# Finer weight blocks for the third gate/up chunk of the first feed-forward stage, with its opening schedule on ScalarE, VectorE and TensorE reordered

A Trainium2 kernel in raw Bass, reviewed for correctness before it was run.

## The reference

~~~python
import jax, jax.numpy as jnp
from jax import lax
import numpy as np
D_MODEL = 1024
BATCH = 1
SEQ = 256
DEPTH = 2
ATT_HEADS = 4
D_ATT = D_MODEL // 2
ATT_DV = D_ATT // ATT_HEADS
ATT_DK = ATT_DV // 2
CC_CH = D_MODEL // 4
CC_GROUPS = 4
CC_K = 31
SC_CH = D_MODEL // 4
SC_K = 3
D_MIX = D_ATT + CC_CH + SC_CH
Q_COLS = ATT_HEADS * 2 * ATT_DK
K_COLS = ATT_HEADS * 2 * ATT_DK
V_COLS = ATT_HEADS * ATT_DV
CC_COLS = 2 * CC_CH
SC_COLS = 3 * SC_CH
D_IN = Q_COLS + K_COLS + V_COLS + CC_COLS + SC_COLS
D_FF = ((8 * D_MODEL // 3 + 255) // 256) * 256
MEM_LEN = 256
XA_HEADS = 4
XA_HD = D_MODEL // XA_HEADS
Q_BLOCK = 128
EPS = 1e-6
kernel_name = "hymba_style_diffattn_conformer_shortconv_hybrid"
def rms_norm(x, g):
    xf = x.astype(jnp.float32)
    y = xf * lax.rsqrt(jnp.mean(xf * xf, axis=-1, keepdims=True) + EPS)
    return (y * g.astype(jnp.float32)).astype(x.dtype)
def layer_norm(x, g, b):
    xf = x.astype(jnp.float32)
    mu = jnp.mean(xf, axis=-1, keepdims=True)
    var = jnp.mean(jnp.square(xf - mu), axis=-1, keepdims=True)
    y = (xf - mu) * lax.rsqrt(var + EPS)
    return (y * g.astype(jnp.float32) + b.astype(jnp.float32)).astype(x.dtype)
def swiglu(h, w_gate, w_up, w_down):
    return (jax.nn.silu(h @ w_gate) * (h @ w_up)) @ w_down
def causal_depthwise_conv(u, w):
    k_w, c = w.shape
    return lax.conv_general_dilated(
        u, w[:, None, :].astype(u.dtype), window_strides=(1,), padding=[(k_w - 1, 0)],
        dimension_numbers=("NWC", "WIO", "NWC"), feature_group_count=c)
def diff_attention(q, k, v, lam, slopes):
    b, t = q.shape[0], q.shape[1]
    n_blocks = t // Q_BLOCK
    kpos = jnp.arange(t)
    scale = ATT_DK ** -0.5
    def block(i):
        start = i * Q_BLOCK
        qb = lax.dynamic_slice_in_dim(q, start, Q_BLOCK, axis=1)
        s = jnp.einsum("bqhcd,bkhcd->bhcqk", qb, k).astype(jnp.float32) * scale
        dist = (start + jnp.arange(Q_BLOCK))[:, None] - kpos[None, :]
        bias = -slopes[:, None, None] * dist.astype(jnp.float32)[None]
        s = jnp.where((dist >= 0)[None, None, None], s + bias[None, :, None], -jnp.inf)
        p = jax.nn.softmax(s, axis=-1)
        a = p[:, :, 0] - lam * p[:, :, 1]
        return jnp.einsum("bhqk,bkhd->bqhd", a.astype(v.dtype), v)
    out = lax.map(block, jnp.arange(n_blocks))
    return jnp.moveaxis(out, 0, 1).reshape(b, t, ATT_HEADS, ATT_DV)
def setup_inputs(seed: int = 0) -> dict:
    key = jax.random.key(seed)
    ks = iter(jax.random.split(key, 40))
    def nrm(shape, scale):
        return jax.random.normal(next(ks), shape, jnp.float32) * scale
    def gain(shape):
        return 1.0 + nrm(shape, 0.02)
    L, D, F = DEPTH, D_MODEL, D_FF
    return {
        "x": nrm((BATCH, SEQ, D), 1.0),
        "mem": nrm((BATCH, MEM_LEN, D), 1.0),
        "ffn1_norm": gain((L, D)),
        "ffn1_w_gate": nrm((L, D, F), D ** -0.5),
        "ffn1_w_up": nrm((L, D, F), D ** -0.5),
        "ffn1_w_down": nrm((L, F, D), F ** -0.5),
        "mix_norm": gain((L, D)),
        "w_in": nrm((L, D, D_IN), D ** -0.5),
        "lam_q1": nrm((L, ATT_DK), 0.1),
        "lam_k1": nrm((L, ATT_DK), 0.1),
        "lam_q2": nrm((L, ATT_DK), 0.1),
        "lam_k2": nrm((L, ATT_DK), 0.1),
        "diff_subln": gain((L, ATT_DV)),
        "cc_dw": nrm((L, CC_K, CC_CH), CC_K ** -0.5),
        "cc_dw_b": nrm((L, CC_CH), 0.01),
        "cc_ln_g": gain((L, CC_CH)),
        "cc_ln_b": nrm((L, CC_CH), 0.01),
        "sc_dw": nrm((L, SC_K, SC_CH), SC_K ** -0.5),
        "w_out": nrm((L, D_MIX, D), D_MIX ** -0.5),
        "xa_norm": gain((L, D)),
        "mem_norm": gain((L, D)),
        "xa_wq": nrm((L, D, XA_HEADS * XA_HD), D ** -0.5),
        "xa_wkv": nrm((L, D, 2 * XA_HEADS * XA_HD), D ** -0.5),
        "xa_wo": nrm((L, XA_HEADS * XA_HD, D), D ** -0.5),
        "ffn2_norm": gain((L, D)),
        "ffn2_w_gate": nrm((L, D, F), D ** -0.5),
        "ffn2_w_up": nrm((L, D, F), D ** -0.5),
        "ffn2_w_down": nrm((L, F, D), F ** -0.5),
        "final_norm": gain((D,)),
    }
def reference(x, mem, ffn1_norm, ffn1_w_gate, ffn1_w_up, ffn1_w_down, mix_norm, w_in,
              lam_q1, lam_k1, lam_q2, lam_k2, diff_subln, cc_dw, cc_dw_b, cc_ln_g, cc_ln_b,
              sc_dw, w_out, xa_norm, mem_norm, xa_wq, xa_wkv, xa_wo, ffn2_norm, ffn2_w_gate,
              ffn2_w_up, ffn2_w_down, final_norm):
    b, t, _ = x.shape
    slopes = 2.0 ** (-8.0 * jnp.arange(1, ATT_HEADS + 1, dtype=jnp.float32) / ATT_HEADS)
    for l in range(DEPTH):
        x = x + 0.5 * swiglu(rms_norm(x, ffn1_norm[l]), ffn1_w_gate[l], ffn1_w_up[l], ffn1_w_down[l])
        z = rms_norm(x, mix_norm[l]) @ w_in[l]
        zq, zk, zv, zc, zs = jnp.split(
            z, np.cumsum([Q_COLS, K_COLS, V_COLS, CC_COLS])[:].tolist(), axis=-1)
        lam_init = 0.8 - 0.6 * float(np.exp(-0.3 * l))
        lam = (jnp.exp(jnp.sum(lam_q1[l].astype(jnp.float32) * lam_k1[l].astype(jnp.float32)))
               - jnp.exp(jnp.sum(lam_q2[l].astype(jnp.float32) * lam_k2[l].astype(jnp.float32)))
               + lam_init)
        q = zq.reshape(b, t, ATT_HEADS, 2, ATT_DK)
        k = zk.reshape(b, t, ATT_HEADS, 2, ATT_DK)
        v = zv.reshape(b, t, ATT_HEADS, ATT_DV)
        o_att = diff_attention(q, k, v, lam, slopes)
        o_att = (rms_norm(o_att, diff_subln[l]) * (1.0 - lam_init)).reshape(b, t, D_ATT)
        ca, cg = jnp.split(zc, 2, axis=-1)
        u = ca * jax.nn.sigmoid(cg)
        u = causal_depthwise_conv(u, cc_dw[l]) + cc_dw_b[l]
        o_cc = jax.nn.silu(layer_norm(u, cc_ln_g[l], cc_ln_b[l]))
        gb, gc, hs = jnp.split(zs, 3, axis=-1)
        o_sc = gb * causal_depthwise_conv(gc * hs, sc_dw[l])
        x = x + jnp.concatenate([o_att, o_cc, o_sc], axis=-1) @ w_out[l]
        hq = (rms_norm(x, xa_norm[l]) @ xa_wq[l]).reshape(b, t, XA_HEADS, XA_HD)
        kv = rms_norm(mem, mem_norm[l]) @ xa_wkv[l]
        mk, mv = jnp.split(kv.reshape(b, MEM_LEN, 2, XA_HEADS, XA_HD), 2, axis=2)
        mk, mv = mk[:, :, 0], mv[:, :, 0]
        s = jnp.einsum("bqhd,bmhd->bhqm", hq, mk).astype(jnp.float32) * (XA_HD ** -0.5)
        p = jax.nn.softmax(s, axis=-1).astype(mv.dtype)
        o = jnp.einsum("bhqm,bmhd->bqhd", p, mv).reshape(b, t, XA_HEADS * XA_HD)
        x = x + o @ xa_wo[l]
        x = x + 0.5 * swiglu(rms_norm(x, ffn2_norm[l]), ffn2_w_gate[l], ffn2_w_up[l], ffn2_w_down[l])
    return rms_norm(x, final_norm)
_drawn_inputs = setup_inputs
def setup_inputs(seed=0):
    import zlib
    import numpy as np
    out = dict(_drawn_inputs(seed))
    spreads = {}
    factors = {'ffn1_norm': 3.739,
     'lam_q1': 3.103,
     'lam_k2': 2.801,
     'diff_subln': 4.854,
     'cc_dw_b': 7.347,
     'cc_ln_g': 6.607,
     'cc_ln_b': 8.0,
     'xa_norm': 8.0,
     'mem_norm': 8.0,
     'ffn2_norm': 6.05,
     'final_norm': 2.745}
    for name, (base, spread) in spreads.items():
        noise = np.random.default_rng([zlib.crc32(name.encode()), seed]).standard_normal(out[name].shape)
        drawn = base * np.exp(spread * noise) if base else spread * noise
        out[name] = __import__('jax').numpy.asarray(drawn.astype(out[name].dtype))
    for name, factor in factors.items():
        out[name] = (out[name] * factor).astype(out[name].dtype)
    return out
~~~

## The kernel before

This version passed the check below.

Parts that the change does not touch are left out, as marked.

~~~python
from contextlib import ExitStack
import concourse.bass as bass
from concourse import mybir
F32 = mybir.dt.float32
F32R = mybir.dt.float32r
BF16 = mybir.dt.bfloat16
ALU = mybir.AluOpType
ACT = mybir.ActivationFunctionType
AX_X = mybir.AxisListType.X
P = 128
EPS = 1e-6
NORMS = ("ffn1_norm", "mix_norm", "xa_norm", "ffn2_norm", "mem_norm")
D, T, L, F = 1024, 256, 2, 2816
HEADS, DK, DV = 4, 64, 128
CC, KC, KS = 256, 31, 3
XH, XD = 4, 256
KD = D // P
TT = T // P
N = 512
CF = P
STEPS = F // CF
LAST = STEPS - 1
BLOCK = 2048
RING = 3 * BLOCK
LOADS = 12
SLOTS_H = 4
OUT_ORDER = (3, 2, 0, 1)
AHEAD = 0
PIECES = ((0, 4),)
FFN_BLOCKS = 3 * STEPS
MIDDLE = 11 + 8 + 4 + 4 + 4
NB = 2 * FFN_BLOCKS + MIDDLE
NIN, NKV, NOUT, NQ, NO = 13, 8, 4, 6, 4
def head_parts(q):
    return ((0, 1), (1, 2), (2, 4), (4, 6), (6, 8)) if q == 0 else ((0, 4), (4, 8))
def late_parts(l, f, c):
    return ((0, 4), (4, 8)) if (l, f) == (0, 0) and c in (2, 3) else ((0, 8),)
def layer_blocks(l):
    def ffn(f):
        stage = f"ffn{f + 1}"
        for ks in head_parts(4 * l + 3 * f):
            for c in range(2):
                yield (stage, ("gu", c) + ks), 256 * (ks[1] - ks[0])
        for c in range(2, STEPS):
            for ks in late_parts(l, f, c):
                yield (stage, ("gu", c) + ks), 256 * (ks[1] - ks[0])
            if c < STEPS - 2:
                yield (stage, ("down", c - 2)), D
        for c in range(STEPS - 4, STEPS - 2):
            yield (stage, ("down", c)), D
        yield (stage, ("last",)), 2 * D
    yield from ffn(0)
    for stage, n in (("in", NIN), ("kv", NKV), ("out", NOUT), ("q", NQ), ("o", NO)):
        for i in range(n):
            yield (stage, i), BLOCK // 2 if stage in ("in", "q") and i < 4 else BLOCK
    yield from ffn(1)
RING_BLOCKS = [((l,) + name, width) for l in range(L) for name, width in layer_blocks(l)]
INDEX = {name: i for i, (name, width) in enumerate(RING_BLOCKS)}
def ring_places():
    place, before, at = [], [], 0
    for i, (_, w) in enumerate(RING_BLOCKS):
        at = 0 if at + w > RING else at
        same = [j for j in range(i) if place[j] < at + w and at < place[j] + RING_BLOCKS[j][1]]
        place.append(at)
        before.append(max(same) + 1 if same else 0)
        at += w
    return place, before
PLACE, BEFORE = ring_places()
A_PAIR = (1, 0, 2, 3)
A_CC, A_SC, A_ATT = 0, 2, 4
C_GAIN = 0
C_SUB = C_GAIN + 8 * len(NORMS)
C_CCW = C_SUB + 1
C_CCB = C_CCW + 2 * KC
C_LNG = C_CCB + 2
C_LNB = C_LNG + 2
C_SCW = C_LNB + 2
C_LAM = C_SCW + 2 * KS
C_INIT = C_LAM + 4 * DK
C_REST = C_INIT + 1
NPAR = C_REST + 1
K_ID = 0
K_MEAN = K_ID + P
K_DIST = K_MEAN + P
NCONST = K_DIST + TT * T
MASKED = 1e38
class Signals:
    def __init__(self, sem, events):
        self.sem, self.order, self.n, self.next = sem, {e: i for i, e in enumerate(events)}, len(events), 0
        assert len(self.order) == self.n
    def one(self, event):
        assert self.order[event] == self.next % self.n, event
        self.next += 1
        return 1
    def at(self, layer, event):
        return layer * self.n + self.order[event] + 1
def hymba_kernel(nc, x_d, mem_d, memT_d, w_d, par_d, const_d, fin_d, out_d):
    ctx = ExitStack()
    with ctx:
        def sb(name, shape, dt=F32):
            return ctx.enter_context(nc.sbuf_tensor(name, shape, dt))
        def sem(name):
            return ctx.enter_context(nc.semaphore(name))
        def overlay(first, second):
            with nc.sbuf_tensor(*first) as early:
                pass
            return early, ctx.enter_context(nc.sbuf_tensor(*second))
# ... lines 108 to 141 left out
        tail = scratch[:, 0:2 * T].rearrange("p (b t) -> p b t", b=2)
        gu = scratch[:, 2 * T:4 * T].rearrange("p (b t) -> p b t", b=2)
        sg = scratch[:, 4 * T:5 * T]
        hT = scratch[:, 5 * T:6 * T]
# ... lines 146 to 184 left out
        GG = ctx.enter_context(nc.psum_tensor("G", [P, 4, N], F32))
        G = [GG[:, i, :] for i in range(4)]
        DB = [ctx.enter_context(nc.psum_tensor(f"D{i}", [P, N], F32)) for i in range(4)]
# ... lines 188 to 212 left out
        s_alo = sem("a_lo_ready")
        s_ssq = sem("ssq_ready")
        s_first = sem("first_tile_squares_ready")
        s_rinv = sem("rinv_ready")
# ... lines 217 to 241 left out
        att_pe = signals("att_pe", ["qT0", "qT1", "kT0", "kT1", "S0", "S1"] + [
            f"{e}{u + d}" for u in units for e, d in (("pv", -1), ("aT", 0), ("S", 2))
            if 0 <= u + d < len(units) and f"{e}{u + d}" != "pv7"] + ["pv7", "oT0", "oT1"])
        att_act = signals("att_act", ["q", "qT", "k", "kT", "v", "elam", "exp0"] + [
            e for u in units for e in
# ... lines 247 to 256 left out
        SCALE = DK ** -0.5
        XSCALE = XD ** -0.5
        SLOPES = [2.0 ** (-8.0 * (h + 1) / HEADS) for h in range(HEADS)]
        def part(i):
            return slice(PLACE[i], PLACE[i] + RING_BLOCKS[i][1])
        def heads(l, stage):
            return [i for i, ((bl, bs, n), _) in enumerate(RING_BLOCKS)
                    if (bl, bs) == (l, stage) and (n in (0, 1, 2, 3) if stage in ("in", "q") else n[0] == "gu" and n[1] < 2)]
        def after_ffn(l, f):
            return heads(l, "in") if f == 0 else heads(l + 1, "ffn1") if l + 1 < L else []
        def last_of(l, stage):
            n = {"ffn1": ("last",), "ffn2": ("last",), "out": NOUT - 1, "o": NO - 1}[stage]
            return INDEX[l, stage, n]
        LAST_STAGES = ("ffn1", "out", "o", "ffn2")
        FACTORS = (0.5, 1.0, 1.0, 0.5)
        ENDS = ((0, 0, N), (0, N, D), (1, 0, N), (1, N, D))
        def gu_end(l, f, c):
            ks = head_parts(4 * l + 3 * f)[-1] if c < 2 else late_parts(l, f, c)[-1]
            return INDEX[l, f"ffn{f + 1}", ("gu", c) + ks] + 1
        def chunk(l, f, c):
            return 2 * STEPS * l + STEPS * f + c + 1
# ... lines 278 to 291 left out
        STORED = ((0, 0, N), (0, N, D), (1, 0, 3 * P), (1, 3 * P, D))
# ... lines 293 to 299 left out
        XA_S = (DB[0], DB[1], G[2], G[3])
        XA_PT = (DB[2], DB[3], G[0], G[1])
        XA_O = G
        block = ctx.enter_context(nc.Block())
        @block.sync
        def _(sp):
            def source(i):
                (l, stage, n), w = RING_BLOCKS[i]
                if stage[:3] != "ffn":
                    at = l * NB + FFN_BLOCKS + {"in": 0, "kv": 11, "out": 19, "q": 23, "o": 27}[stage]
                    at, start = (at + n, 0) if stage not in ("in", "q") else (
                        (at + n // 2, n % 2 * w) if n < 4 else (at + n - 2, 0))
                    return w_d[at:at + 1].rearrange("a p n -> p a n")[:, :, start:start + w]
                base = l * NB + (0 if stage == "ffn1" else FFN_BLOCKS + MIDDLE)
                if n[0] == "gu":
                    at, (k0, k1) = base + (3 * n[1] - 1 if n[1] else 0) + n[2] // 4, n[2:]
                    if k1 - k0 == 8:
# ... lines 317 to 337 left out
            for i, ((l, stage, n), _) in enumerate(RING_BLOCKS):
# ... lines 339 to 341 left out
                if i == 9:
                    sp.dma_start(const[:, K_MEAN:K_DIST], const_d[:, K_MEAN:K_DIST]).then_inc(s_mean, 16)
                if (l, stage, n) == (0, "ffn1", ("down", 0)):
                    load_par(0)
                if (stage, n) == ("ffn1", ("down", 4)):
                    sp.dma_start(m_raw[:, :, :], memT_d).then_inc(s_mraw, 16)
                if (l, stage, n) == (0, "ffn1", ("down", 5)):
                    sp.dma_start(vx[:, :, :], mem_d.rearrange("(t p) n -> p t n", p=P)).then_inc(s_mem, 16)
                if (stage, n) == ("ffn2", ("down", 4)) and l + 1 < L:
                    load_par(l + 1)
            sp.dma_start(fing, fin_d).then_inc(s_fing, 16)
# ... lines 353 to 358 left out
        def _(pool):
# ... lines 360 to 375 left out
            def norm(l, phase):
                pool.wait_ge(s_ssq, l * 4 + phase + 1)
                if (l, phase) == (0, 0):
                    pool.wait_ge(s_first, 2)
# ... lines 380 to 389 left out
                norm(l, 1)
                for t in range(TT):
                    squares = (att_act, att_dve)[t]
                    pool.wait_ge(squares.sem, squares.at(l, f"sso{t}"))
                    nc.gpsimd.tensor_tensor(varo[:, t, :], sso[:, t, :], over_dv[:, 0:HEADS], ALU.mult)
                    pool.drain()
                    rsqrt(ro[:, t, :], varo[:, t, :], varo[:, t, :], HEADS
                          ).then_inc(att_pool.sem, att_pool.one(f"ro{t}"))
                norm(l, 2)
                norm(l, 3)
        @block.scalar
        def _(act):
            A = nc.scalar.activation
            def split_block(i):
                if BEFORE[i]:
                    act.wait_ge(s_blk, BEFORE[i])
                act.wait_ge(w_in[i % LOADS], 16 * (i // LOADS + 1))
                A(w_hi[:, part(i)], w_raw[:, part(i)], ACT.Copy).then_inc(s_hi, 1)
            def split(l, stage, n):
                split_block(INDEX[l, stage, n] if stage[:3] == "ffn" else INDEX[l, stage, 0] + n)
            def a_hi_part(q, ks):
                for k in ks:
                    act.wait_ge(s_xT, 8 * q + k + 1)
                    if q == 0 and k >= 4:
                        act.wait_ge(s_alo, k - 3)
                    elif k >= 6:
                        act.wait_ge(s_alo, 8 * q + k - 1)
                    A(a_hi[:, k, :], xT(k, q), ACT.Copy, scale=gain(NORMS[q % 4], k)).then_inc(s_ahi, 1)
            def squares(q, n):
                for t in range(TT):
                    act.drain()
                    act.wait_ge(s_xup, 4 * (q - 1) + 2 * n + t + 1)
                    last = A(junk[:, 0:N], x[:, t, n * N:(n + 1) * N], ACT.Square, scale=D ** -0.5,
                             accum_out=ssq[:, n, t:t + 1])
                if n == 1:
                    last.then_inc(s_ssq, 1)
            def norm_start(q):
                squares(q, 0)
                a_hi_part(q, range(4))
                squares(q, 1)
                a_hi_part(q, range(4, 8))
            def first_norm():
                parts = head_parts(0)
                def part_of(p, c):
                    split(0, "ffn1", ("gu", c) + parts[p])
                def second_tile_squares(n):
                    act.drain()
                    for p in ((0, 1, 2), (3, 4))[n]:
                        act.wait_ge(s_x[p], 16)
                    return A(junk[:, 0:N], x[:, 1, n * N:(n + 1) * N], ACT.Square, scale=D ** -0.5,
                             accum_out=ssq[:, n, 1:2])
                a_hi_part(0, range(*parts[0]))
                part_of(0, 1)
                for p in (1, 2):
                    a_hi_part(0, range(*parts[p]))
                    part_of(p, 0)
                    part_of(p, 1)
                second_tile_squares(0)
                part_of(3, 0)
                a_hi_part(0, range(*parts[3]))
                part_of(3, 1)
                part_of(4, 0)
                a_hi_part(0, range(*parts[4]))
                second_tile_squares(1).then_inc(s_ssq, 1)
                part_of(4, 1)
                split(0, "ffn1", ("gu", 2, 0, 4))
                copy_tail(0, 0, 0)
                split(0, "ffn1", ("gu", 2, 4, 8))
                broadcast(0, 0)
                split(0, "ffn1", ("down", 0))
                silu(0, 0, 0)
                split(0, "ffn1", ("gu", 3, 0, 4))
                hidden_hi(0, 0, 0)
            def copy_tail(l, f, c):
                act.wait_ge(s_blk, gu_end(l, f, c))
                A(tail[:, :, :], GG[:, 2 * (c % 2):2 * (c % 2) + 2, T:], ACT.Copy).then_inc(s_tail, 1)
            def silu(l, f, c):
                act.wait_ge(s_gu, chunk(l, f, c))
                A(sg[:, :], gu[:, 0, :], ACT.Silu).then_inc(s_silu, 1)
            def hidden_hi(l, f, c):
                act.wait_ge(s_h, chunk(l, f, c))
                A(hT_hi[:, c % SLOTS_H, :], hT[:, :], ACT.Copy).then_inc(s_hhi, 1)
            def broadcast(l, f):
                act.wait_ge(s_bc, 2 * l + f + 1)
                A(rinv_bc[:, :], DB[0][:, 0:T], ACT.Copy, scale=float(CC)).then_inc(s_rbc, 1)
            def memory_hi(l, k):
                act.wait_ge(s_mraw, 16 * l + 16)
                A(m_hi[:, k, :], m_raw[:, k, :], ACT.Copy, scale=gain("mem_norm", k)).then_inc(s_mhi, 1)
            def memory_squares(t):
                act.drain()
                act.wait_ge(s_mem, 16)
                last = A(junk[:, :], vx[:, t, :], ACT.Square, scale=D ** -0.5, accum_out=ssm[:, t:t + 1])
                if t == TT - 1:
                    last.then_inc(s_ssm, 1)
            def ffn(l, f):
                stage = f"ffn{f + 1}"
                if (l, f) == (0, 0):
                    first_norm()
                else:
                    norm_start(4 * l + 3 * f)
                    split(l, stage, ("gu", 2, 0, 8))
                    split(l, stage, ("down", 0))
                    copy_tail(l, f, 0)
                    broadcast(l, f)
                    silu(l, f, 0)
                    hidden_hi(l, f, 0)
                for c in range(1, STEPS):
                    copy_tail(l, f, c)
                    if c + 2 < STEPS:
                        split(l, stage, ("gu", c + 2) + late_parts(l, f, c + 2)[-1])
                    if c == STEPS - 2:
                        split(l, stage, ("last",))
                    nexts = after_ffn(l, f) if c == LAST else []
                    for i in nexts[0:1]:
                        split_block(i)
                    silu(l, f, c)
                    if c < STEPS - 4:
                        split(l, stage, ("down", c))
                    if c == STEPS - 3:
                        split(l, stage, ("down", c - 1))
                    hidden_hi(l, f, c)
                    if c == STEPS - 3:
                        split(l, stage, ("down", c))
                    for i in nexts[1:]:
                        split_block(i)
                    if f == 0 and 7 <= c < 15:
                        memory_hi(l, c - 7)
                    if (l, f) == (0, 0) and 15 <= c < 17:
                        memory_squares(c - 15)
            def mixer(l):
# ... lines 520 to 578 left out
                def exp(u):
                    W = P * (u // HEADS + 1)
# ... lines 581 to 718 left out
                if p == 2:
                    scaled(1)
            scaled(2)
            act.wait_ge(s_fin[2], 1)
            t, lo, hi = STORED[2]
            act.dma_start(out_d[tok(t), lo:hi], y[:, t, lo:hi]).then_inc(s_out, 16)
        @block.vector
        def _(dve):
            V = nc.vector
            def split_block(i):
                dve.wait_ge(s_hi, i)
                V.tensor_tensor(w_lo[:, part(i)], w_raw[:, part(i)], w_hi[:, part(i)].bitcast(F32), ALU.subtract
                                ).then_inc(s_lo, 1)
            def split(l, stage, n):
                split_block(INDEX[l, stage, n] if stage[:3] == "ffn" else INDEX[l, stage, 0] + n)
            def a_lo_part(q, ks):
                for k in ks:
                    dve.wait_ge(s_ahi, 8 * q + k + 1)
                    V.scalar_tensor_tensor(a_lo[:, k, :], xT(k, q), gain(NORMS[q % 4], k),
                                           a_hi[:, k, :].bitcast(F32), ALU.mult, ALU.subtract).then_inc(s_alo, 1)
            def x_update(n, factor):
                for t in range(TT):
                    xs = x[:, t, n * N:(n + 1) * N]
                    V.scalar_tensor_tensor(xs, DB[2 * n + t][:, :], factor, xs, ALU.mult, ALU.add
                                           ).then_inc(s_xup, 1)
            def first_half(q):
                dve.wait_ge(s_half, q + 1)
                x_update(0, FACTORS[q % 4])
            def second_half(q):
                dve.wait_ge(s_blk, last_of(q // 4, LAST_STAGES[q % 4]) + 1)
                x_update(1, FACTORS[q % 4])
            def norm_lo(q):
                a_lo_part(q, range(0, 2))
                second_half(q - 1)
                a_lo_part(q, range(2, 8))
            def first_norm():
                dve.wait_ge(w_in[0], 16)
                V.tensor_copy(w_hi[:, part(0)], w_raw[:, part(0)])
                dve.drain()
                V.tensor_tensor(w_lo[:, part(0)], w_raw[:, part(0)], w_hi[:, part(0)].bitcast(F32), ALU.subtract
                                ).then_inc(s_lo, 1)
                dve.wait_ge(s_gain, 16)
                parts = head_parts(0)
                def part_of(p, c):
                    split(0, "ffn1", ("gu", c) + parts[p])
                def first_tile_squares(n):
                    for p in ((0, 1, 2), (3, 4))[n]:
                        dve.wait_ge(s_x[p], 16)
                    xs = x[:, 0, n * N:(n + 1) * N]
                    V.scalar_tensor_tensor(on_sb[:, n, :, :].rearrange("p h d -> p (h d)"), xs, 1.0 / D, xs, ALU.mult, ALU.mult,
                                           accum_out=ssq[:, n, 0:1]).then_inc(s_first, 1)
                a_lo_part(0, range(*parts[0]))
                part_of(0, 1)
                for p in (1, 2):
                    a_lo_part(0, range(*parts[p]))
                    part_of(p, 0)
                    part_of(p, 1)
                first_tile_squares(0)
                part_of(3, 0)
                a_lo_part(0, range(*parts[3]))
                part_of(3, 1)
                part_of(4, 0)
                a_lo_part(0, range(*parts[4]))
                first_tile_squares(1)
                part_of(4, 1)
                split(0, "ffn1", ("gu", 2, 0, 4))
                dve.wait_ge(s_mean, 16)
                V.tensor_copy(mean_r[:, :], mean_w)
                dve.wait_ge(s_id, 1)
                rinv_diag(0, 0)
                pair_sum(0, 0, 0)
                split(0, "ffn1", ("gu", 2, 4, 8))
                pair_scale(0, 0, 0)
                split(0, "ffn1", ("down", 0))
                hidden(0, 0, 0)
                split(0, "ffn1", ("gu", 3, 0, 4))
                hidden_lo(0, 0, 0)
            def rinv_diag(l, f):
                dve.wait_ge(s_rinv, 4 * l + 3 * f + 1)
                for t in range(TT):
                    V.tensor_scalar(diag_hi[:, tok(t)], ident, rinv[:, t:t + 1], None, ALU.mult)
                dve.drain()
                for t in range(TT):
                    last = V.scalar_tensor_tensor(diag_lo[:, tok(t)], ident, rinv[:, t:t + 1], diag_hi[:, tok(t)].bitcast(F32),
                                                  ALU.mult, ALU.subtract)
                last.then_inc(s_diag, 1)
            def pair_sum(l, f, c):
                dve.wait_ge(s_tail, chunk(l, f, c))
                V.tensor_tensor(gu[:, :, :], GG[:, 2 * (c % 2):2 * (c % 2) + 2, 0:T], tail[:, :, :], ALU.add
                                ).then_inc(s_sum, 1)
            def pair_scale(l, f, c):
                if c == 0:
                    dve.wait_ge(s_rbc, 2 * l + f + 1)
                dve.drain()
                V.tensor_tensor(gu[:, :, :], gu[:, :, :],
                                rinv_bc[:, :].rearrange("p (b t) -> p b t", b=1).to_broadcast([P, 2, T]), ALU.mult
                                ).then_inc(s_gu, 1)
            def hidden(l, f, c):
                dve.wait_ge(s_silu, chunk(l, f, c))
                V.tensor_tensor(hT[:, :], gu[:, 1, :], sg[:, :], ALU.mult).then_inc(s_h, 1)
            def hidden_lo(l, f, c):
                dve.wait_ge(s_hhi, chunk(l, f, c))
                V.tensor_tensor(hT_lo[:, c % SLOTS_H, :], hT[:, :], hT_hi[:, c % SLOTS_H, :].bitcast(F32),
                                ALU.subtract).then_inc(s_hlo, 1)
            def memory_lo(l, k):
                dve.wait_ge(s_mhi, KD * l + k + 1)
                V.scalar_tensor_tensor(m_lo[:, k, :], m_raw[:, k, :], gain("mem_norm", k),
                                       m_hi[:, k, :].bitcast(F32), ALU.mult, ALU.subtract).then_inc(s_mlo, 1)
            def ffn(l, f):
                stage = f"ffn{f + 1}"
                if (l, f) == (0, 0):
                    first_norm()
                else:
                    norm_lo(4 * l + 3 * f)
                    rinv_diag(l, f)
                    split(l, stage, ("gu", 2, 0, 8))
                    split(l, stage, ("down", 0))
                    pair_sum(l, f, 0)
                    pair_scale(l, f, 0)
                    hidden(l, f, 0)
                    hidden_lo(l, f, 0)
                for c in range(1, STEPS):
                    pair_sum(l, f, c)
                    pair_scale(l, f, c)
                    if c + 2 < STEPS:
                        split(l, stage, ("gu", c + 2) + late_parts(l, f, c + 2)[-1])
                    if c == STEPS - 2:
                        split(l, stage, ("last",))
                    nexts = after_ffn(l, f) if c == LAST else []
                    hidden(l, f, c)
                    if c < STEPS - 4:
                        split(l, stage, ("down", c))
# ... lines 851 to 855 left out
                    for i in nexts[0:3]:
                        split_block(i)
                    if f == 0 and 7 <= c < 15:
                        memory_lo(l, c - 7)
                if after_ffn(l, f):
                    first_half(4 * l + 3 * f)
                    split_block(after_ffn(l, f)[3])
            def mixer(l):
# ... lines 864 to 947 left out
                def scores(u):
                    t, h = u // HEADS, u % HEADS
                    W = P * (t + 1)
# ... lines 951 to 964 left out
                def combine(u):
                    W = P * (u // HEADS + 1)
# ... lines 967 to 1166 left out
        def _(pe):
            M = nc.tensor.matmul
            TR = nc.tensor.transpose
# ... lines 1170 to 1176 left out
            def wide(l, stage, i, ahi, alo, banks, ks, cols=N, ready=None, between=None):
                whi, wlo = weights(INDEX[l, stage, i])
                for n, k in enumerate(ks):
                    if n == 2 and between is not None:
                        between()
                    if ready is not None:
                        pe.wait_ge(s_alo, ready + k + 1)
                    for t in range(TT):
# ... lines 1185 to 1188 left out
            def tall(l, stage, i, hi, lo, banks, ks, ready=None, between=None):
                whi, wlo = weights(INDEX[l, stage, i])
                for n, k in enumerate(ks):
                    if n == len(ks) // 2 and between is not None:
                        between()
                    if ready is not None:
                        pe.wait_ge(s_alo, ready + k + 1)
                    for d in range(4):
                        out = banks[d // 2][:, d % 2 * T:(d % 2 + 1) * T]
                        w = slice(n * N + d * P, n * N + (d + 1) * P)
                        M(out, whi[:, w], hi[:, k, :], start=k == 0 and d % 2 == 0, stop=False)
                        M(out, whi[:, w], lo[:, k, :], start=False, stop=False)
                        last = M(out, wlo[:, w], hi[:, k, :], start=False, stop=k == KD - 1 and d % 2 == 1)
                last.then_inc(s_blk, 1)
            def first_down(l, stage, i, hi, lo, ks, between):
# ... lines 1204 to 1213 left out
            def down(l, stage, i, hi, lo, ks, start, between=None):
                whi, wlo = weights(INDEX[l, stage, i])
                for n, k in enumerate(ks):
                    if n == 1 and between is not None:
                        between()
                    for c in range(2):
                        w = slice(n * D + c * N, n * D + (c + 1) * N)
                        for t in range(TT):
                            last = product(DB[2 * c + t][:, :], hi[:, k, tok(t)], lo[:, k, tok(t)], whi[:, w],
                                           wlo[:, w], start and n == 0, False)
                last.then_inc(s_blk, 1)
            def last_down(q, hi, lo, ks):
# ... lines 1226 to 1238 left out
            def x_transposes(q, ks):
                if q == 0:
                    pe.wait_ge(s_x[[p[0] for p in head_parts(0)].index(ks[0])], 16)
                for k in ks:
                    for t in range(TT):
                        last = TR(xT(k, q)[:, tok(t)], x[:, t, k * P:(k + 1) * P], ident)
                    if k < 4 or q == 0:
                        last.then_inc(s_xT, 1)
                if ks[-1] == 7 and q:
                    last.then_inc(s_xT, 4)
            def second_transposes(q):
# ... lines 1250 to 1252 left out
                for i in range(4):
                    if i == 1:
                        second_transposes(q)
                    form(l, stage, i, a_hi, a_lo, G[0:2], range(2 * i, 2 * i + 2), ready=8 * q)
            def gate_up(l, f, c, ks, ready=None):
                for (bl, stage, n), _ in RING_BLOCKS:
                    if (bl, stage) == (l, f"ffn{f + 1}") and n[0:2] == ("gu", c) and n[2] <= ks[0] < n[3]:
                        k0, k1 = n[2:4]
                        whi, wlo = weights(INDEX[bl, stage, n])
                banks = G[2 * (c % 2):2 * (c % 2) + 2]
                for k in ks:
                    if ready is not None:
                        pe.wait_ge(s_alo, ready + k + 1)
                    both = a[:, k, :, :].rearrange("p a t -> p (a t)")
                    for b in range(2):
                        at = (2 * (k - k0) + b) * P
                        M(banks[b], whi[:, at:at + P], both, start=k == 0, stop=False)
                for k in ks:
                    for b in range(2):
                        at = (2 * (k - k0) + b) * P
                        last = M(banks[b][:, T:], wlo[:, at:at + P], a[:, k, 0, :], start=False, stop=k == KD - 1)
                if ks[-1] == k1 - 1:
                    last.then_inc(s_blk, 1)
            def transpose_pairs(src, banks, signals_, names):
                for b, bank in enumerate(banks):
                    for i in range(2):
                        for t in range(TT):
                            last = TR(bank[:, i * T + t * P:i * T + (t + 1) * P], src(t, 2 * b + i), ident)
                    if names[b]:
                        last.then_inc(signals_.sem, signals_.one(names[b]))
            def warm(n, cols=T):
                for _ in range(n):
                    M(DB[3][:, 0:cols], acc[:, 0, 0:P], acc[:, 1, 0:cols], start=True, stop=True)
            def ffn(l, f):
                stage, q = f"ffn{f + 1}", 4 * l + 3 * f
                parts = head_parts(0) if q == 0 else [(k, k + 2) for k in range(0, KD, 2)]
                if q == 0:
                    x_transposes(q, range(*parts[1]))
                    warm(1, P)
                for p, ks in enumerate(parts):
                    if p == 1 and q:
                        second_transposes(q)
                    if (q, p) == (0, 3):
                        x_transposes(q, range(*parts[4]))
                    gate_up(l, f, 0, range(*ks), ready=8 * q)
                    if q == 0 and p in (0, 2):
                        x_transposes(q, range(*parts[{0: 2, 2: 3}[p]]))
                    gate_up(l, f, 1, range(*ks))
                def rinv_broadcast():
                    pe.wait_ge(s_diag, 2 * l + f + 1)
                    M(DB[0][:, 0:T], mean_r[:, :], diag_hi, start=True, stop=False)
                    M(DB[0][:, 0:T], mean_r[:, :], diag_lo, start=False, stop=True).then_inc(s_bc, 1)
                if q:
                    rinv_broadcast()
                def hidden_ready(c):
                    pe.wait_ge(s_hlo, chunk(l, f, c))
                def down_chunk(c):
                    hidden_ready(c)
                    down(l, stage, ("down", c), hT_hi, hT_lo, (c % SLOTS_H,), c == 0)
                for c in range(2, STEPS):
                    pe.wait_ge(s_sum, chunk(l, f, c - 2))
                    for ks in ((0, 2), (2, 4), (4, 8)) if (q, c) == (0, 2) else late_parts(l, f, c):
                        gate_up(l, f, c, range(*ks))
                        if (q, c, ks) == (0, 2, (0, 2)):
                            rinv_broadcast()
                    if c < STEPS - 2:
                        down_chunk(c - 2)
                down_chunk(STEPS - 4)
                down_chunk(STEPS - 3)
                hidden_ready(LAST)
                ks = ((STEPS - 2) % SLOTS_H, LAST % SLOTS_H)
                if q < 4 * L - 1:
                    last_down(q, hT_hi, hT_lo, ks)
                    return
                whi, wlo = weights(last_of(l, stage))
                for t, at, end in ENDS:
                    c = at // N
                    for n, k in enumerate(ks):
                        w = slice(n * D + at, n * D + end)
                        last = product(DB[2 * c + t][:, at - c * N:end - c * N], hT_hi[:, k, tok(t)], hT_lo[:, k, tok(t)],
                                       whi[:, w], wlo[:, w], False, n == 1)
                    last.then_inc(s_piece, 1)
            def mixer(l):
                first_blocks(l, "in", 4 * l + 1, wide)
                wide(l, "in", 4, a_hi, a_lo, G[2:4], range(4))
                pe.wait_ge(conv_dve.sem, conv_dve.at(l, "u"))
                transpose_pairs(lambda t, i: u_sb[:, t, i * P:(i + 1) * P], [DB[0]], conv_pe, ["uT"])
                if l == 0:
                    pe.wait_ge(s_mdiag, 1)
                    for t in range(TT):
                        last = M(DB[3][:, tok(t)], mean_w, std[:, tok(t)], start=True, stop=True)
                    last.then_inc(s_mbc, 1)
                wide(l, "in", 5, a_hi, a_lo, G[2:4], range(4, 8))
                wide(l, "in", 6, a_hi, a_lo, G[0:2], range(8), cols=CC)
                pe.wait_ge(conv_act.sem, conv_act.at(l, "gbc"))
                wide(l, "in", 7, a_hi, a_lo, G[2:4], range(4))
                pe.wait_ge(conv_dve.sem, conv_dve.at(l, "gch"))
                transpose_pairs(lambda t, i: gch[:, t, i * P:(i + 1) * P], [DB[1]], conv_pe, ["sT"])
                transpose_pairs(lambda t, i: gbc[:, t, i * P:(i + 1) * P], [DB[2]], conv_pe, ["gbT"])
                wide(l, "in", 8, a_hi, a_lo, G[2:4], range(4, 8))
                wide(l, "in", 9, a_hi, a_lo, G[0:2], range(4))
                pe.wait_ge(att_act.sem, att_act.at(l, "q"))
                if l == 0:
                    pe.wait_ge(s_mrbc, 1)
                transpose_pairs(lambda t, i: zqk[:, 0, t, i * P:(i + 1) * P], [DB[3], DB[0]], att_pe, ["qT0", "qT1"])
                wide(l, "in", 10, a_hi, a_lo, G[0:2], range(4, 8))
                wide(l, "in", 11, a_hi, a_lo, G[2:4], range(4))
                pe.wait_ge(conv_act.sem, conv_act.at(l, "gbT"))
                pe.wait_ge(att_act.sem, att_act.at(l, "k"))
                transpose_pairs(lambda t, i: zqk[:, 1, t, i * P:(i + 1) * P], [DB[1], DB[2]], att_pe, ["kT0", "kT1"])
                wide(l, "in", 12, a_hi, a_lo, G[2:4], range(4, 8))
                def S(u):
                    t, h = u // HEADS, u % HEADS
                    W = P * (t + 1)
                    if u:
                        pe.wait_ge(att_dve.sem, att_dve.at(l, f"max{u - 1}"))
                    products = ((qk_hi, qk_hi), (qk_hi, qk_lo), (qk_lo, qk_hi))
                    for n, (q, k) in enumerate(products):
                        for c in range(2):
                            r = slice(c * DK, (c + 1) * DK)
                            last = M(DB[c][:, 0:W], q[r, h, tok(t)], k[r, HEADS + h, 0:W], start=n == 0, stop=n == 2)
                    last.then_inc(att_pe.sem, att_pe.one(f"S{u}"))
                def aT(u):
# ... lines 1376 to 1399 left out
                BETWEEN = {0: lambda: S(1), 4: lambda: moment("mean", A_ATT, DB[2]),
# ... lines 1401 to 1498 left out
def kernel(**inputs):
# ... lines 1500 to 1516 left out
    for l in range(L):
        def ffn(n):
            gate, up, down = (a[f"ffn{n}_w_{k}"][l] for k in ("gate", "up", "down"))
            for c in range(STEPS + 1):
                s = slice(c * CF, (c + 1) * CF)
                both = np.concatenate([gate[:, s], up[:, s]], 1)
                if c == 0 and n == 1:
                    for k, end in PIECES:
                        put(both[k * P:end * P])
# ... lines 1526 to 1579 left out
    args = [nc.dram_tensor(k, v.shape, F32, kind="ExternalInput").ap() for k, v in arrays.items()]
    out = nc.dram_tensor("out_dram", (T, D), F32, kind="ExternalOutput").ap()
# ... lines 1582 to 1585 left out
~~~

## The change

The change shortens the opening of the first feed-forward stage. The first half of chunk 2's gate/up weights now arrives as two ring blocks, (0,2) and (2,4), so TensorE can start on the first as soon as it is split. The second halves of the row squares move ahead of the last head part, so the reciprocal norm is ready earlier. `pair_sum(0, 0, 0)` moves ahead of `rinv_diag(0, 0)`, so the banks of chunk 0 are released to chunk 2 sooner.

~~~diff
--- before.py
+++ after.py
@@ -33,9 +33,11 @@
 NIN, NKV, NOUT, NQ, NO = 13, 8, 4, 6, 4
 def head_parts(q):
     return ((0, 1), (1, 2), (2, 4), (4, 6), (6, 8)) if q == 0 else ((0, 4), (4, 8))
 def late_parts(l, f, c):
-    return ((0, 4), (4, 8)) if (l, f) == (0, 0) and c in (2, 3) else ((0, 8),)
+    if (l, f) != (0, 0) or c not in (2, 3):
+        return ((0, 8),)
+    return ((0, 2), (2, 4), (4, 8)) if c == 2 else ((0, 4), (4, 8))
 def layer_blocks(l):
     def ffn(f):
         stage = f"ffn{f + 1}"
         for ks in head_parts(4 * l + 3 * f):
@@ -447,13 +449,14 @@
                 second_tile_squares(0)
                 part_of(3, 0)
                 a_hi_part(0, range(*parts[3]))
                 part_of(3, 1)
+                second_tile_squares(1).then_inc(s_ssq, 1)
                 part_of(4, 0)
                 a_hi_part(0, range(*parts[4]))
-                second_tile_squares(1).then_inc(s_ssq, 1)
                 part_of(4, 1)
-                split(0, "ffn1", ("gu", 2, 0, 4))
+                split(0, "ffn1", ("gu", 2, 0, 2))
+                split(0, "ffn1", ("gu", 2, 2, 4))
                 copy_tail(0, 0, 0)
                 split(0, "ffn1", ("gu", 2, 4, 8))
                 broadcast(0, 0)
                 split(0, "ffn1", ("down", 0))
@@ -776,18 +779,19 @@
                 first_tile_squares(0)
                 part_of(3, 0)
                 a_lo_part(0, range(*parts[3]))
                 part_of(3, 1)
+                first_tile_squares(1)
                 part_of(4, 0)
                 a_lo_part(0, range(*parts[4]))
-                first_tile_squares(1)
-                part_of(4, 1)
-                split(0, "ffn1", ("gu", 2, 0, 4))
                 dve.wait_ge(s_mean, 16)
                 V.tensor_copy(mean_r[:, :], mean_w)
+                part_of(4, 1)
+                split(0, "ffn1", ("gu", 2, 0, 2))
+                split(0, "ffn1", ("gu", 2, 2, 4))
+                pair_sum(0, 0, 0)
                 dve.wait_ge(s_id, 1)
                 rinv_diag(0, 0)
-                pair_sum(0, 0, 0)
                 split(0, "ffn1", ("gu", 2, 4, 8))
                 pair_scale(0, 0, 0)
                 split(0, "ffn1", ("down", 0))
                 hidden(0, 0, 0)
@@ -1310,9 +1314,9 @@
                     hidden_ready(c)
                     down(l, stage, ("down", c), hT_hi, hT_lo, (c % SLOTS_H,), c == 0)
                 for c in range(2, STEPS):
                     pe.wait_ge(s_sum, chunk(l, f, c - 2))
-                    for ks in ((0, 2), (2, 4), (4, 8)) if (q, c) == (0, 2) else late_parts(l, f, c):
+                    for ks in late_parts(l, f, c):
                         gate_up(l, f, c, range(*ks))
                         if (q, c, ks) == (0, 2, (0, 2)):
                             rinv_broadcast()
                     if c < STEPS - 2:
~~~

## The check

The check is the build for the chip, then a run in the instruction-level simulator with its race detector on. The run must end, and the outputs must be finite and agree with the reference within bounds. The ways it can end:

A. it passes
B. a data race: two accesses to the same memory (SBUF, PSUM or DRAM) that nothing orders, a PSUM bank conflict among them
C. a semaphore race: a wait that different increments can meet, or an increment or clear that is not ordered with a wait and can change what the wait sees
D. deadlock or hang: instructions wait on each other for ever, whether the build finds the cycle, the simulator stops, or the run times out
E. NaN or inf turns up in an output or on the way
F. wrong values: finite, but they differ from the reference by more than the check allows
G. a read of memory that was never written or still holds another tile's data, or an access out of bounds
H. the build refuses the kernel: no space, an operand or instruction that the hardware rules do not allow, or a check of the builder such as low-precision accumulation
I. the chip stops the program with an error

## The review, before the run

**Ring numbering.** Blocks 0–9 are the head, five parts by two chunks. Chunk 2 becomes blocks 10 (0,2), 11 (2,4) and 12 (4,8). `("down", 0)` moves to 13, and chunk 3 to 14 and 15.
- ScalarE splits 1…9, 10, 11, then after `copy_tail` 12, 13, 14, and 15 in the loop. VectorE follows the same order.
- TensorE consumes in the same order, and `gate_up` increments `s_blk` once per block through `ks[-1] == k1 - 1`.
- The counts on `s_hi`, `s_lo` and `s_blk` therefore still equal block indices. `gu_end` still takes the (4,8) part.

**Placement.** The head fills 0–4096. Block 10 sits at 4096 (512 wide), 11 at 4608 (512), and 12 at 5120 (1024), which ends exactly at 6144 = `RING`. Block 13 wraps to 0 with `BEFORE` = 4, block 14 has 6, block 15 has 8, block 16 has 10 and block 17 has 13. No weight bytes are reused early.

**Load semaphores: the least trusted place.** Block i signals `w_in[i % LOADS]`, with `LOADS = 12`.
- Before the change exactly twelve blocks (0–11) fitted in the first pass of the ring. Block 12 was then `("down", 0)` with `BEFORE` = 4, so its load had to follow the use of block 0.
- Now thirteen blocks fit. Block 12 is ("gu", 2, 4, 8), and 12 % 12 = 0, so it shares `w_in[0]` with block 0. It overlaps no earlier block, so `BEFORE[12]` = 0.
- `ring_places` derives `before` from overlapping bytes alone and knows nothing of `LOADS`.
- If the elided issue code waits only on `BEFORE[i]`, the sync engine issues load 12 without knowing that load 0 has landed or been waited for.
- VectorE opens with `dve.wait_ge(w_in[0], 16)`. Up to sixteen increments from each of two loads in flight can meet that wait.
- The Trainium skill's DMA page says that a DMA's increments come from engines finishing independently, that loads issued from one engine do not complete in FIFO order, and it advises one semaphore per in-flight slot. Issue order on one queue closes nothing.
- ScalarE's wait for block 12 needs 32 and is sound. The wait for 16 is not.
- Block 13 on `w_in[1]` has `BEFORE` = 4, so it follows block 1. Later blocks are at least 1024 wide, so at most six fit in the ring. Block 12 is the only bad pair.
- The suspicion fails only if the left-out issue lines also wait for block i − 12.

**Deadlock.** `pair_sum` now precedes `rinv_diag`. It needs `s_tail` ≥ 1, and `copy_tail` needs `s_blk` ≥ 9. TensorE reaches that with blocks up to 8 and all eight `a_lo` parts, which VectorE finishes earlier. TensorE then passes `s_sum`, consumes block 10 and waits for `s_diag`. `rinv_diag` depends on Pool, on loads and on the squares, which ScalarE and VectorE issue earlier. Block 12 on VectorE needs ScalarE's split after `copy_tail`. No cycle.

**PSUM.** Chunk 0 in G[0:2] is read by ScalarE and then by VectorE through `s_tail`. Chunk 2 rewrites those banks only after `s_sum`. Meanwhile chunk 1 uses G[2:4]. `start=k == 0` still occurs once per bank, so splitting the block does not reset the accumulation. Safe.

**Squares and norm.** Both moved calls wait for `s_x[3]` and `s_x[4]`. Increments of `s_first` (2) and `s_ssq` (1) are unchanged. ScalarE keeps its drain before `junk` is rewritten. Safe.

**mean_r.** The copy still waits for `s_mean` and precedes `rinv_diag`, whose drain and `s_diag` cover TensorE's read. The load at `i == 9` is still after the head.

**Source indexing.** Chunk 2 parts (0,2) and (2,4) both map to packed block base + 5, as the head does for chunk 1. The elided slicing must already handle parts inside a packed half. Low risk.

**Numerics.** The product order and the operands are unchanged.

Chances: A 16%, B 6%, C 70%, D 3%, E 0.5%, F 2%, G 1%, H 1%, I 0.5%.

Forecast: C.

## The result

The version failed with a semaphore race.

~~~text
SemaphoreRace: SP (I-69) increments semaphore 114:w_loaded0 from 16 to 32 and is not ordered after DVE (I-2600)'s wait for it >= 16, which can be met by SP (I-52) (incremented it to 16) and also by this update: on hardware the wait may pass after either.
~~~

## The repair

A later version passed the same check. Against the failing version:

~~~diff
--- before.py
+++ after.py
@@ -16,19 +16,19 @@
 XH, XD = 4, 256
 KD = D // P
 TT = T // P
 N = 512
 CF = P
 STEPS = F // CF
 LAST = STEPS - 1
 BLOCK = 2048
 RING = 3 * BLOCK
-LOADS = 12
+LOADS = 14
 SLOTS_H = 4
 OUT_ORDER = (3, 2, 0, 1)
 AHEAD = 0
 PIECES = ((0, 4),)
 FFN_BLOCKS = 3 * STEPS
 MIDDLE = 11 + 8 + 4 + 4 + 4
 NB = 2 * FFN_BLOCKS + MIDDLE
 NIN, NKV, NOUT, NQ, NO = 13, 8, 4, 6, 4
 def head_parts(q):
~~~

## Why

**The fault.** One line of the change adds a block: `return ((0, 2), (2, 4), (4, 8)) if c == 2 else ((0, 4), (4, 8))`. The constant `LOADS = 12` stayed as it was, and ScalarE's `act.wait_ge(w_in[i % LOADS], 16 * (i // LOADS + 1))` shows that block i signals `w_in[i % LOADS]`.

The head is ten blocks, 0 to 9, of widths 256, 256, 256, 256 and six times 512. They fill columns 0 to 4096 of a ring of `RING = 3 * BLOCK`, which is 6144.

- Before the change, blocks 10 and 11 were 1024 wide each and ended at 6144. Twelve blocks filled the first pass. Block 12 was `("down", 0)`, wrapped to column 0, and overlapped blocks 0 to 3, so `BEFORE[12]` was 4. It also used `w_in[0]`, but its load came after the use of block 0. That version passed.
- After the change, blocks 10 and 11 are 512 wide each and block 12, `("gu", 2, 4, 8)`, takes 5120 to 6144. Thirteen blocks fit in the first pass. Block 12 overlaps nothing earlier, so `place.append(at)` and `before.append(max(same) + 1 if same else 0)` give it `BEFORE[12] = 0`.

Since 12 % 12 is 0, blocks 0 and 12 now share a semaphore and nothing holds the second load back.

The only VectorE wait shown on a weight-load semaphore (`w_in`) is the first line of its `first_norm`: `dve.wait_ge(w_in[0], 16)`. Block 0 takes `w_in[0]` from 0 to 16, and block 12 takes it from 16 to 32. This matches the message: an increment of `w_loaded0` "from 16 to 32" that "is not ordered after" VectorE's wait for 16, which the increment to 16 can also meet. ScalarE's wait for block 12 asks for 32, which only both loads together can reach, so it is not the one named.

**The repair.** Its only line is `LOADS = 14`. Block 12 moves to `w_in[12]` and block 13 to `w_in[13]`. The next user of `w_in[0]` is block 14, which lies at 1024 to 2048 over blocks 4 and 5, so `BEFORE[14]` is 6. Its load then follows VectorE's split of block 0, which follows the wait. Block 15 on `w_in[1]` has `BEFORE` 8. Later blocks are at least 1024 wide, so at most six lie in the ring at once and a distance of 14 is always covered.

This is a cure. The two loads no longer share a counter, and the next load to share it is held back by the ring.

**What is not involved.** The moved squares, the moved `pair_sum`, the moved `mean_r` copy, the two `split` calls and the simplified TensorE loop all remain in the passing version. So does the three-way split itself: it is sound once there are enough load semaphores.

**Not settled.** The sync engine's issue lines are left out, so its wait on `BEFORE[i]` is inferred. The earlier version supports that inference, since it passed with the same sharing and `BEFORE[12]` of 4. By the same arithmetic `LOADS = 13` should also do, because block 13 would use `w_in[0]` with `BEFORE` 4; not run.

## On a chip

It could do harm: the Trainium skill's DMA page reports that two loads in flight on one semaphore let a wait pass before the earlier load has fully landed, seen on trn2 as stale data. Here VectorE would copy and split part of block 0 of `w_raw` before it arrived, giving wrong values without an error. It would need some engine's share of block 0 to lag until block 12's increments arrive, twelve weight loads later in issue order, so it may be rare; no chip run is shown.

## The review in hindsight

The review named the fault and chose the right letter. The step that decided it was to recount the ring after the split, "Now thirteen blocks fit", and then to set that count against `LOADS = 12`. It next computed both quantities for block 12: 12 % 12 = 0 for the semaphore and `BEFORE[12]` = 0 for the ordering.

It also looked for the particular wait that two increments can meet. It kept VectorE's wait for 16 apart from ScalarE's wait for 32, which is sound. The message names exactly the former.

It saw that in the old version `BEFORE` = 4 put block 12's load after the use of block 0. It stated openly that left-out issue lines could still have closed the gap. No real flaw: its check that block 12 was the only bad pair agrees with the repair, which gives that block another semaphore and passes.

## What to carry to other kernels

When a change splits a transfer into smaller ones, recount how many fit in the buffer before the first reuse of bytes, and compare that with the number of semaphores that are reused by a modulo. Waits derived from overlapping bytes protect the buffer; they protect a shared semaphore where they also order the second load after the wait on the first. For each semaphore used twice, look for what orders the second increment after the wait on the first. Issue order on one DMA queue does not, since the skill says completion there is not FIFO.
